# A change to a kernel

A Trainium2 kernel in raw Bass. Each change is traced through the code before it is run; then its result is given, and at the end why.

## The inputs

From the reference program:

~~~python
D_MODEL = 1024
BATCH = 1
SEQ = 256
DEPTH = 2
N_MIXERS = 4
D_FF = 2816
MEM_LEN = 256
X_HEADS = 4
X_HEAD_DIM = 128
X_WIDTH = X_HEADS * X_HEAD_DIM
POOL_WINDOWS = (2, 4, 8, 16)
POOL_GROUPS = len(POOL_WINDOWS)
POOL_GROUP_DIM = D_MODEL // POOL_GROUPS
DIFF_HEAD_DIM = 64
DIFF_HEADS = D_MODEL // (2 * DIFF_HEAD_DIM)
DIFF_QK = DIFF_HEADS * 2 * DIFF_HEAD_DIM
DIFF_V = DIFF_HEADS * 2 * DIFF_HEAD_DIM
Q_BLOCK = 128
MLSTM_HEADS = 4
MLSTM_HEAD_DIM = D_MODEL // MLSTM_HEADS
MLSTM_CONV = 4
MLSTM_CHUNK = 64
GLA_HEADS = 4
GLA_KEY_DIM = D_MODEL // 2 // GLA_HEADS
GLA_VALUE_DIM = D_MODEL // GLA_HEADS
GLA_GATE_RANK = 16
GLA_TAU = 16.0
GLA_CHUNK = 64
NORM_EPS = 1e-6
SUBLN_EPS = 1e-5
POOL_IN = D_MODEL + X_WIDTH
DIFF_IN = 2 * DIFF_QK + DIFF_V + X_WIDTH
MLSTM_IN = 4 * D_MODEL + 2 * MLSTM_HEADS + X_WIDTH
GLA_IN = 2 * GLA_HEADS * GLA_KEY_DIM + 2 * D_MODEL + GLA_GATE_RANK + X_WIDTH
MIX_OUT = D_MODEL + X_WIDTH
DEPTH_2 = 1
N_MEM = 256
NEG_INF = -1e30
def setup_inputs(seed=0):
    out = dict(first_inputs(seed))
    for name, value in second_inputs(seed + 1).items():
        if name != "x":
            out[name + "_2"] = value
    return out
def setup_inputs(seed=0):
    import zlib
    import numpy as np
    out = dict(_drawn_inputs(seed))
    spreads = {}
    factors = {'mem_norm_g': 5.274, 'diff_norm_g': 3.784}
    for name, (base, spread) in spreads.items():
        noise = np.random.default_rng([zlib.crc32(name.encode()), seed]).standard_normal(out[name].shape)
        drawn = base * np.exp(spread * noise) if base else spread * noise
        out[name] = __import__('jax').numpy.asarray(drawn.astype(out[name].dtype))
    for name, factor in factors.items():
        out[name] = (out[name] * factor).astype(out[name].dtype)
    return out
~~~

## The kernel

This version passes the check below. Parts that the changes do not touch are left out, as marked.

~~~python
import math
from contextlib import ExitStack
import numpy as np
import concourse.bass as bass
from concourse import mybir
F32 = mybir.dt.float32
F32R = mybir.dt.float32r
ALU = mybir.AluOpType
ACT = mybir.ActivationFunctionType
AX = mybir.AxisListType
P = 128
D = 1024
S = 256
KT = D // P
# ... lines 15 to 19 left out
RING = 3
# ... lines 21 to 31 left out
GAIN = {name: KT * n for n, name in enumerate(GAINS)}
DIFF_G = KT * len(GAINS)
N_VECS = DIFF_G + 1
TABLES = {}
# ... lines 36 to 42 left out
def tables():
    t = np.zeros((P, N_TABLES), np.float32)
    def put(name, a):
        at, width = TABLES[name]
# ... lines 47 to 83 left out
class Plan:
# ... lines 85 to 94 left out
        self.stat = 0
# ... lines 96 to 99 left out
        self.y_copied = 0
# ... lines 101 to 106 left out
        self.mem = 0
        self.hn = 0
    def add(self, kind, **k):
        k["kind"] = kind
        self.items.append(k)
        return k
# ... lines 113 to 126 left out
    def statistic(self, of, slot):
        self.add("stat", n=self.stat, of=of, slot=slot)
        self.stat += 1
# ... lines 130 to 138 left out
        it = self.add("prep", gain=gain, resid=resid, first=self.acts, acts_free=self.acts_users,
                      x_new=self.x_new, y=self.y, y_chunk=self.y_chunk, x_turned=self.x_turned, n=self.stat,
                      double=double, wait=wait)
# ... lines 142 to 210 left out
    def project(self, source, col, dest, at, of="x"):
# ... lines 212 to 215 left out
    def project_tokens(self, source, col, dest, at, of="x"):
        for k_half in range(2):
            self.chunk("rows_half", (*source, "half", (k_half, col)), e=self.e, k_half=k_half, dest=dest, at=at,
                       of=of, acts=self.acts if of == "x" else self.mem, free=self.bank_free(2))
# ... lines 220 to 306 left out
        self.pl, self.units, self.which = pl, units, which
        self.squared = self.normed = self.split = 0
# ... lines 309 to 324 left out
def make_plan():
    pl = Plan()
# ... lines 327 to 331 left out
        pl.draining = True
        for step in steps:
            assert step() != "blocked"
        pl.draining = False
# ... lines 336 to 363 left out
    pl.draining = True
    while next(ticks, "end") != "end":
        pass
    pl.draining = False
# ... lines 368 to 376 left out
        pl.tile_at[t] = pl.mixed
# ... lines 378 to 396 left out
    for name, pair in (("q", 0), ("k", 0), ("q", 1), ("v", 0), ("k", 1), ("q", 2), ("k", 2), ("q", 3), ("k", 3),
                       ("v", 2)):
        mine = heads[2 * pair:2 * pair + 2]
        if name == "v":
            pl.project_tokens(w, 2 * D + pair * COLS, "v", pair * COLS)
            pl.ready_v(heads[2 * pair:2 * pair + 4])
        else:
            pl.project(w, {"q": 0, "k": D}[name] + pair * COLS, name, 2 * pair)
# ... lines 405 to 414 left out
    pl.ffn("ffn_w_up", "ffn_w_down", (1, 1), [
        lambda: pl.add("load_mem2_tok", c=pl.c),
        lambda: mem_stat(1),
        lambda: pl.spread("mem")])
    pl.prep("both", 0.5, pl.last_down, double=True)
    w = ("w_in_2", 0)
    moba = [unit_of(h, shape=CAUSAL, table="mask", scale=64 ** -0.5, q=("q", h // 2), k=("k", h // 2),
                    rows=(64 * (h % 2), 64 * (h % 2) + 64), v=("v", 64 * h), v_width=64, out="mix",
                    tile=h // 2, out_row=64 * (h % 2)) for h in range(8)]
    ret = [unit_of(h, shape=CAUSAL, table="decay", scale=1.0, q=("k", 4 + h // 2), k=("k", 6 + h // 2),
                   rows=(64 * (h % 2), 64 * (h % 2) + 64), v=("v", 512 + h * P), out="obuf") for h in range(4)]
    ticks = pl.ticks(moba[0:4] + ret + moba[4:8])
    norms = HeadNorms(pl, ret, "ret")
    pl.project(w, 0, "q", 0)
    pl.spread("x")
    pl.project(w, 512, "k", 0)
    pl.rope("q", 0, "moba", pl.read - 1)
    pl.project(w, 1536, "k", 4)
    pl.rope("k", 0, "moba", pl.read - 1)
    pl.ready(moba[0:4])
    pl.project(w, 1792, "k", 6)
    pl.rope("k", 4, "ret", pl.read - 1)
# ... lines 437 to 447 left out
    pl.add("gate_silu", read=pl.read - 1, at=0)
# ... lines 449 to 451 left out
    pl.add("gate_silu", read=pl.read - 1, at=2)
# ... lines 453 to 499 left out
def lay_out_chunk(inputs, source, out):
    name, idx, how, at = source
# ... lines 502 to 509 left out
        out.reshape(P, 4, 512)[...] = v.transpose(1, 0, 2)
    elif how == "cols":
        v = w.reshape(KT, P, -1)[:, :, at:at + COLS].transpose(1, 0, 2)
        out.reshape(P, KT, COLS)[...] = v
    elif how == "rows":
        v = w[2 * P * at:2 * P * (at + 1)].reshape(2, P, D).transpose(1, 0, 2)
        out.reshape(P, 2, D)[...] = v
    else:
        out.reshape(P, 8, COLS)[...] = w.reshape(8, P, COLS).transpose(1, 0, 2)
def build(nc, A, plan):
    items = plan.items
    N = plan.c
    assert len(plan.chunks) == N
    with ExitStack() as ctx:
        def sb(name, shape, dt=F32):
            return ctx.enter_context(nc.sbuf_tensor(name, shape, dt))
        def sem(name):
            return ctx.enter_context(nc.semaphore(name))
        raw = sb("raw", [P, RAW, CHUNK])
        w_hi = sb("w_hi", [P, RING, CHUNK], F32R)
        w_lo = sb("w_lo", [P, RING, CHUNK], F32R)
        x = sb("x_res", [P, 2, D])
        acts_h = sb("acts_h", [P, KT, S], F32R)
        acts_l = sb("acts_l", [P, KT, S], F32R)
        mix_h = sb("mix_h", [P, 12, S], F32R)
        mix_l = sb("mix_l", [P, 12, S], F32R)
        mem_k = sb("mem_k", [P, KT, S])
        mem_v = sb("mem_v", [P, 2, D])
        work = sb("work", [P, 3 * KT * S])
        obuf = sb("obuf", [P, KT, S])
        sq = sb("sq", [P, KT, S])
        four = sb("four", [P, 4, 512])
# ... lines 542 to 548 stand in the diff
        both_g = sb("both_g", [P, KT])
        tabs = sb("tabs", [P, N_TABLES])
        q_t = work[:, 0:KT * S].rearrange("p (k t) -> p k t", t=S)
        k_t = work[:, KT * S:2 * KT * S].rearrange("p (k t) -> p k t", t=S)
# ... lines 553 to 556 left out
        mem_tok = v_t
# ... lines 558 to 562 left out
        dests = {"q": q_t, "k": k_t, "xq": xq, "rg": xq, "mem_k": mem_k[:]}
        tok_dests = {"v": v_t, "mem_v": mem_v[:]}
        mem_sources = {"mem": k_t, "mem2": obuf[:]}
        mem_base = {"mem": MEM_TILE, "mem2": 4}
# ... lines 567 to 569 left out
        rotated = sq[:, 4:6, :]
        unread = [sq[:, 2 * b:2 * b + 2, :].rearrange("p a b -> p (a b)") for b in range(4)]
        p_slots = [four[:, 0, :], four[:, 1, :], sq[:, 6:8, :].rearrange("p a b -> p (a b)")]
# ... lines 573 to 581 stand in the diff
        lam_prod = masked[:, 1, 0:128].rearrange("p (a b) -> p a b", a=2)
        def table(name):
            at, width = TABLES[name]
            return tabs[:, at:at + width]
        def gain_col(name, kt):
            if name == "both":
                return both_g[:, kt:kt + 1]
            at = GAIN[name] + kt
            return vecs[:, at:at + 1]
        eps_col = {0: table("eps")[:, 0:1], 1: table("eps")[:, 1:2]}
        ident, ones = table("ident"), table("ones")
        acc_bank = [ctx.enter_context(nc.psum_tensor(f"acc{b}", [P, 512], F32)) for b in range(4)]
        prod_bank = [ctx.enter_context(nc.psum_tensor(f"prod{b}", [P, 512], F32)) for b in range(2)]
        aux = ctx.enter_context(nc.psum_tensor("aux", [P, 512], F32))
        o_bank = ctx.enter_context(nc.psum_tensor("o_bank", [P, 2, S], F32))
        acc = [b[:] for b in acc_bank]
        prod_flat = [b[:] for b in prod_bank]
        prod = [b[:].rearrange("p (a b) -> p a b", a=2) for b in prod_bank]
        score = acc[0:2]
        p_turned = acc[2:4]
# ... lines 602 to 606 left out
        lam_loaded = sem("lam_loaded")
        mem_loaded = sem("mem_loaded")
        mem_tok_loaded = sem("mem_tok_loaded")
        gain_row_loaded = sem("gain_row_loaded")
        hi_done = sem("hi_done")
        lo_done = sem("lo_done")
        chunk_used = sem("chunk_used")
# ... lines 614 to 625 left out
        mem_hi = sem("mem_hi")
        mem_lo = sem("mem_lo")
        y_squared = sem("y_squared")
# ... lines 629 to 636 stand in the diff
        score_done = sem("score_done")
        decayed = sem("decayed")
        max_done = sem("max_done")
# ... lines 640 to 657 left out
        by_name = {"acts_lo": acts_lo, "y_copied": y_copied, "exp_done": exp_done, "decayed": decayed,
# ... lines 659 to 678 left out
        def _(sp):
            weights = A["weights"]
            sp.dma_start(vecs[:], A["vecs"]).then_inc(vecs_loaded, 16)
            sp.dma_start(q_t[:, 0:4], A["x_t"][:, 0:4]).then_inc(xt_loaded[0], 16)
            sp.dma_start(raw[:, 0], weights[0]).then_inc(raw_loaded[0], 16)
            sp.dma_start(q_t[:, 4:8], A["x_t"][:, 4:8]).then_inc(xt_loaded[1], 16)
            sp.dma_start(raw[:, 1], weights[1]).then_inc(raw_loaded[1], 16)
            sp.dma_start(x[:], A["x"]).then_inc(x_loaded, 16)
            sp.dma_start(tabs[:], A["tabs"]).then_inc(tabs_loaded, 16)
# ... lines 688 to 698 left out
            for b in range(4):
                t, cols = piece(b)
                sp.wait_ge(x_new, first + b + 1)
                sp.dma_start(A["out"][:, t, cols], x[:, t, cols]).then_inc(stored, 16)
# ... lines 703 to 716 stand in the diff
                    pool.wait_ge(mixed, it["mixed"])
                    pool.dma_start(obuf[:], A["mem2_t"]).then_inc(mem_loaded, 16)
                elif kind == "second_squares":
                    pool.wait_ge(xf_done, 4)
                    pool.dma_start(grow[:], A["gain_rows"][1]).then_inc(gain_row_loaded, 16)
                elif kind == "post_sums" and it["row"] < 3:
                    pool.wait_ge(y_copied, it["y_copied"] + 4)
                    pool.dma_start(grow[:], A["gain_rows"][it["row"] + 1]).then_inc(gain_row_loaded, 16)
        @block.tensor
        def _(pe):
            seen = {"x": 0, "mem": 0, "mem2": 0}
            pending = []
            def column_passes(out, slot, a, moving_hi, moving_lo, first, last):
                wh, wl = w_hi[:, slot, a:a + P], w_lo[:, slot, a:a + P]
# ... lines 731 to 733 left out
            def token_passes(out, slot, a, still_hi, still_lo, first, last):
                wh, wl = w_hi[:, slot, a:a + 512], w_lo[:, slot, a:a + 512]
# ... lines 736 to 738 left out
            def operand(of):
                if of == "x":
                    return acts_lo, acts_h, acts_l, 0
                return mem_lo, mix_h, mix_l, mem_base[of]
# ... lines 743 to 763 left out
            def columns_chunk(it):
                ready, hi, lo, base = operand(it["of"])
                slot, bank = it["c"] % RING, prod[it["e"] % 2]
# ... lines 767 to 776 left out
                mm.then_inc(chunk_used, 1)
            def tokens_chunk(it):
                of = it["of"]
                ready, hi, lo, base = operand(of)
                slot, k_half = it["c"] % RING, it["k_half"]
# ... lines 782 to 797 left out
                mm.then_inc(chunk_used, 1)
            def down_chunk(it):
                slot = it["c"] % RING
                for b in range(4):
# ... lines 802 to 807 left out
                    if b == 3:
                        mm.then_inc(chunk_used, 1)
# ... lines 810 to 819 left out
            def group_chunk(it):
                pe.wait_ge(acts_lo, it["acts"])
                for g in range(4):
# ... lines 823 to 831 left out
                    mm.then_inc(group_done if g < 3 else chunk_used, 1)
# ... lines 833 to 901 left out
            for it in items:
# ... lines 903 to 936 left out
                elif kind == "spread":
                    pe.wait_ge(rstd_done, it["stat"])
                    reader(pe, it["aux_reader"])
                    for t in range(2):
                        mm = pe.matmul(aux[:, t * P:(t + 1) * P], rstd[it["slot"]][:, t:t + 1].broadcast_to([P, P]),
# ... lines 942 to 945 left out
                elif kind == "rope":
                    pe.wait_ge(prod_read, it["read"])
                    reader(pe, it["aux_reader"])
                    pe.matmul(aux[:], table("perm_" + it["which"]),
                              dests[it["dest"]][:, it["at"]:it["at"] + 2, :].rearrange("p a b -> p (a b)"),
# ... lines 951 to 957 left out
        def _(act):
            state = {"split": 0, "target": RING}
            def split(c):
                act.wait_ge(raw_loaded[c % RAW], 16 * (c // RAW + 1))
                if c >= RING:
                    act.wait_ge(chunk_used, c - RING + 1)
                act.copy(w_hi[:, c % RING], raw[:, c % RAW]).then_inc(hi_done, 1)
            def flush(upto=None):
                upto = state["target"] if upto is None else upto
# ... lines 967 to 975 stand in the diff
                    kt = 2 * bank + i
                    act.activation(acts_h[:, kt], acc[bank][:, i * S:(i + 1) * S], ACT.Copy,
                                   scale=gain_col(it["gain"], kt)).then_inc(acts_hi, 1)
            act.wait_ge(vecs_loaded, 16)
            for it in items:
                kind = it["kind"]
                if kind in ("up", "cols", "rows_half", "down", "group"):
                    flush()
                    if kind == "up" and it["k_half"]:
                        act.wait_ge(rstd_done, it["stat"])
                        for t in range(2):
                            if t:
                                act.wait_ge(chunk_used, it["c"] + 1)
# ... lines 989 to 993 left out
                            act.activation(gate_s[:, t], prod_flat[(it["e"] + t) % 2][:, 0:S], ACT.Silu,
                                           scale=rstd["x"][:, t:t + 1]).then_inc(silu_done, 1)
                    elif kind == "group":
                        for g in range(4):
                            if g < 3:
                                act.wait_ge(group_done, g + 1)
                            else:
                                act.wait_ge(chunk_used, it["c"] + 1)
                            for half in range(2):
                                act.activation(mix_h[:, 2 * g + half], prod[(it["e"] + g) % 2][:, half], ACT.Copy,
                                               scale=gain_col("pool_scale", 2 * g + half)).then_inc(mix_hi, 1)
                    state["target"] = it["c"] + 1 + RING
# ... lines 1006 to 1010 left out
                elif kind == "first_prep":
                    for kt in range(KT):
                        act.wait_ge(xt_loaded[kt // 4], 16)
                        act.activation(acts_h[:, kt], q_t[:, kt], ACT.Copy, scale=gain_col(it["gain"], kt)
                                       ).then_inc(acts_hi, 1)
                        if kt == 3:
                            flush(1)
                    flush(2)
# ... lines 1019 to 1025 stand in the diff
                    flush(state["target"] - 1)
                    act.wait_ge(chunk_used, it["acts_free"])
                    act.wait_ge(acts_lo, it["first"])
# ... lines 1029 to 1041 stand in the diff
                elif kind == "second_squares":
# ... lines 1043 to 1049 stand in the diff
                    for b in range(4):
                        if b < 3:
# ... lines 1052 to 1063 stand in the diff
                    if it["users"]:
                        act.wait_ge(chunk_used, it["users"])
# ... lines 1066 to 1074 stand in the diff
                elif kind == "tick":
                    if it["T"] and it["T"][0]["table"] != "decay":
                        unit, j = it["T"]
# ... lines 1078 to 1084 left out
                    if it["S"] and it["S"][0]["table"] != "decay":
# ... lines 1086 to 1089 left out
                        for t, (at, width) in enumerate(unit["shape"]):
                            ins = act.activation(p_slots[j % 3][:, at:at + width], src[:, at:at + width], ACT.Exp,
                                                 bias=small[:, j % 3, 2 + t:3 + t], scale=unit["scale"],
                                                 accum_out=small[:, j % 3, 4 + t:5 + t])
                        ins.then_inc(exp_done, 1)
# ... lines 1095 to 1104 left out
                elif kind == "pool_split":
                    act.wait_ge(chunk_used, it["acts_free"])
# ... lines 1107 to 1110 left out
                elif kind == "head_squares":
# ... lines 1112 to 1114 left out
                    act.activation(hn_sq, obuf[:, 2 * pair:2 * pair + 2], ACT.Square).then_inc(hn_squared, 1)
                elif kind == "head_norm":
                    act.wait_ge(aux_done, it["aux"] + 1)
                    act.activation(hn_root.rearrange("p a b -> p (a b)"), aux[:], ACT.Sqrt,
                                   bias=eps_col[1 if it["which"] == "diff" else 0],
                                   scale=1.0 / P).then_inc(hn_rooted, 1)
# ... lines 1121 to 1125 left out
                elif kind == "gate_silu":
                    act.wait_ge(prod_read, it["read"])
                    act.activation(xq[:, it["at"]:it["at"] + 2], xq[:, it["at"]:it["at"] + 2],
                                   ACT.Silu).then_inc(gated, 1)
                elif kind == "lambda":
                    act.wait_ge(lam_part, 1)
# ... lines 1132 to 1138 stand in the diff
                                  ALU.subtract).then_inc(lo_done, 1)
            def flush(upto=None):
                upto = state["target"] if upto is None else upto
                while state["split"] < min(upto, N):
                    split(state["split"])
                    state["split"] += 1
            def own(ins):
# ... lines 1146 to 1156 stand in the diff
                    kt = 2 * bank + i
                    dve.scalar_tensor_tensor(out=acts_l[:, kt], in0=acc[bank][:, i * S:(i + 1) * S],
                                             scalar=gain_col(it["gain"], kt), in1=acts_h[:, kt].bitcast(F32),
                                             op0=ALU.mult, op1=ALU.subtract).then_inc(acts_lo, 1)
            def add_piece(it, b):
                t, cols = piece(b)
                if it["resid"] == "post":
                    dve.scalar_tensor_tensor(out=x[:, t, cols], in0=ybuf[:, t, cols], scalar=rstd["y"][:, t:t + 1],
                                             in1=x[:, t, cols], op0=ALU.mult, op1=ALU.add).then_inc(x_new, 1)
# ... lines 1166 to 1168 left out
                else:
                    dve.wait_ge(chunk_used, it["y_chunk"])
                dve.scalar_tensor_tensor(out=x[:, t, cols], in0=acc[b], scalar=it["resid"], in1=x[:, t, cols],
                                         op0=ALU.mult, op1=ALU.add).then_inc(x_new, 1)
            def weights(it):
# ... lines 1174 to 1176 left out
                if unit["table"] == "decay":
# ... lines 1178 to 1180 left out
                    dve.tensor_tensor(p[:, 0:S], score[j % 2][:, 0:S], d, ALU.mult)
                    dve.tensor_tensor(p[:, S:S + P], score[j % 2][:, S:S + P], d[:, 0:P],
                                      ALU.mult).then_inc(decayed, 1)
                else:
                    dve.wait_ge(exp_done, unit["max_n"][comp])
                    own(dve.reciprocal(small[:, j % 3, 6:8], small[:, j % 3, 4:6]))
                    if comp == 0:
                        for t, (at, width) in enumerate(unit["shape"]):
                            ins = dve.tensor_scalar(p[:, at:at + width], p[:, at:at + width],
                                                    small[:, j % 3, 6 + t:7 + t], None, ALU.mult)
                        if last:
                            ins.then_inc(weights_done, 1)
                        else:
                            own(ins)
                    else:
                        own(dve.tensor_scalar(small[:, j % 3, 6:8], small[:, j % 3, 6:8], lam[:, 8:9], None,
                                              ALU.mult))
                        for t, (at, width) in enumerate(unit["shape"]):
                            ins = dve.scalar_tensor_tensor(
# ... lines 1200 to 1202 left out
                        ins.then_inc(weights_done, 1)
            def tick(it):
                if it["S"] and it["S"][0]["table"] != "decay":
# ... lines 1206 to 1208 left out
                    if unit["shape"] is not FULL:
                        slope = 1.0 if unit["slope"] is None else unit["slope"] / unit["scale"]
                        own(dve.scalar_tensor_tensor(out=masked[:, j % 2, :], in0=table(unit["table"]), scalar=slope,
                                                     in1=src[:, 0:384], op0=ALU.mult, op1=ALU.add))
                        src = masked[:, j % 2, :]
                    for t, (at, width) in enumerate(unit["shape"]):
                        ins = dve.tensor_reduce(small[:, j % 3, t:t + 1], src[:, at:at + width], AX.X, ALU.max,
                                                negate=True)
                    own(ins)
                    dve.tensor_scalar(small[:, j % 3, 2:4], small[:, j % 3, 0:2], unit["scale"], None,
                                      ALU.mult).then_inc(max_done, 1)
                if it["V"] and it["V"][0]["out"] == "mix":
# ... lines 1221 to 1223 left out
                    for n in range(unit["out_tiles"]):
                        ins = dve.tensor_tensor(mix_l[r0:r1, unit["tile"] + n], o_bank[r0:r1, n],
                                                mix_h[r0:r1, unit["tile"] + n].bitcast(F32), ALU.subtract)
                        ins.then_inc(mixed, 1)
            dve.wait_ge(vecs_loaded, 16)
            own(dve.tensor_tensor(both_g[:], vecs[:, GAIN["final_norm_g"]:GAIN["final_norm_g"] + KT],
                                  vecs[:, GAIN["g_pre_mix"]:GAIN["g_pre_mix"] + KT], ALU.mult))
            for it in items:
                kind = it["kind"]
                if kind in ("up", "cols", "rows_half", "down", "group"):
                    flush()
# ... lines 1235 to 1240 stand in the diff
                                dve.wait_ge(aux_done, it["turned"])
                            dve.scalar_tensor_tensor(
                                out=mid_tok[m % 2][:, t], in0=prod_flat[(it["e"] + t) % 2][:, S:2 * S],
# ... lines 1244 to 1249 stand in the diff
                            else:
                                dve.wait_ge(half_done, it["half"])
                            dve.tensor_scalar(tok_dests[it["dest"]][:, t, it["at"]:it["at"] + 512],
                                              prod_flat[(it["e"] + t) % 2],
                                              rstd["x" if it["of"] == "x" else "mem"][:, t:t + 1], None,
                                              ALU.mult).then_inc(prod_read, 1)
                    elif kind == "cols":
                        dve.wait_ge(rb_done, it["rb"])
                        dve.wait_ge(chunk_used, c + 1)
                        if it["dest"] == "u":
                            out = padded[:, it["at"]:it["at"] + 2, PAD:PAD + S]
                        else:
                            out = dests[it["dest"]][:, it["at"]:it["at"] + 2]
                        dve.tensor_tensor(out, prod[it["e"] % 2],
                                          bcast(rb_of["x" if it["of"] == "x" else "mem"], 2),
                                          ALU.mult).then_inc(prod_read, 1)
                    elif kind == "group":
                        for g in range(4):
                            for half in range(2):
                                tile = 2 * g + half
                                dve.wait_ge(mix_hi, it["mix_hi"] + 2 * g + 2)
                                dve.scalar_tensor_tensor(
                                    out=mix_l[:, tile], in0=prod[(it["e"] + g) % 2][:, half],
                                    scalar=gain_col("pool_scale", tile), in1=mix_h[:, tile].bitcast(F32),
                                    op0=ALU.mult, op1=ALU.subtract).then_inc(mixed, 1)
                    state["target"] = c + 1 + RING
# ... lines 1276 to 1282 left out
                elif kind == "first_prep":
                    for kt in range(KT):
                        dve.wait_ge(acts_hi, kt + 1)
                        dve.scalar_tensor_tensor(out=acts_l[:, kt], in0=q_t[:, kt], scalar=gain_col(it["gain"], kt),
                                                 in1=acts_h[:, kt].bitcast(F32), op0=ALU.mult, op1=ALU.subtract
                                                 ).then_inc(acts_lo, 1)
                        if kt == 3:
                            flush(1)
# ... lines 1291 to 1296 stand in the diff
                        lo_pair(it, 1)
                    else:
                        for b in range(3):
                            add_piece(it, b)
                        lo_pair(it, 0)
# ... lines 1302 to 1308 stand in the diff
                    dve.wait_ge(gain_row_loaded, 16)
                    dve.wait_ge(x_turned, it["x_turned"])
                    for b in range(4):
                        t, cols = piece(b)
                        dve.tensor_tensor(x[:, t, cols], x[:, t, cols], grow[:, cols], ALU.mult).then_inc(xf_done, 1)
                elif kind == "post_sums":
                    dve.wait_ge(gain_row_loaded, 16 * (it["row"] + 1))
                    for b in range(4):
                        t, cols = piece(b)
                        dve.wait_ge(y_squared, it["y_copied"] + b + 1)
                        dve.tensor_tensor(ybuf[:, t, cols], acc[b], grow[:, cols], ALU.mult).then_inc(y_copied, 1)
                elif kind == "mem_prep":
                    for n, (kt, tile) in enumerate(zip(it["kts"], it["tiles"])):
                        dve.wait_ge(mem_hi, it["first"] + n + 1)
                        dve.scalar_tensor_tensor(out=mix_l[:, tile], in0=mem_sources[it["source"]][:, kt],
# ... lines 1324 to 1349 stand in the diff
                                                 scalar=rstd["y"][:, t:t + 1], in1=x[:, t, cols], op0=ALU.mult,
                                                 op1=ALU.add).then_inc(x_new, 1)
                elif kind == "lambda":
                    dve.wait_ge(lam_loaded, 16)
                    own(dve.tensor_tensor(lam_prod, lamb[:, :, 0], lamb[:, :, 1], ALU.mult))
                    dve.tensor_reduce(lam[:, 0:2], lam_prod, AX.X, ALU.add).then_inc(lam_part, 1)
                    dve.wait_ge(lam_part, 2)
                    own(dve.tensor_tensor(lam[:, 4:5], lam[:, 3:4], lam[:, 2:3], ALU.subtract))
                    own(dve.tensor_scalar(lam[:, 8:9], lam[:, 4:5], -LAM_INIT, None, ALU.add))
                    own(dve.tensor_scalar(lam[:, 9:10], vecs[:, DIFF_G:DIFF_G + 1], 1.0 - LAM_INIT, None,
                                          ALU.mult))
# ... lines 1361 to 1364 left out
                elif kind == "rope":
                    dve.wait_ge(aux_done, it["aux"] + 1)
                    t = dests[it["dest"]][:, it["at"]:it["at"] + 2]
                    rot = rotated
                    own(dve.tensor_tensor(rot, aux[:].rearrange("p (a b) -> p a b", a=2),
                                          bcast(table("sin_" + it["which"]), 2), ALU.mult))
                    own(dve.tensor_tensor(t, t, bcast(table("cos_" + it["which"]), 2), ALU.mult))
                    dve.tensor_tensor(t, t, rot, ALU.add).then_inc(roped, 1)
# ... lines 1373 to 1403 left out
                elif kind == "head_norm":
# ... lines 1405 to 1409 left out
                    if it["which"] == "diff":
                        dve.scalar_tensor_tensor(out=hn_on, in0=src, scalar=lam[:, 9:10], in1=r, op0=ALU.mult,
                                                 op1=ALU.mult).then_inc(hn_scaled, 1)
# ... lines 1413 to 1420 left out
                        tile = HN_TILE[it["which"]] + 2 * pair + n
# ... lines 1422 to 1424 left out
def number(plan):
    plan.score_reader, plan.o_reader, plan.squares = {}, {}, {}
    aux_reader = None
    late_readers = []
    n = dict(acc_turned=0, decay=0, o_copied=0, rope=0, max=0, turned=0, o_hi=0, mix_hi=0, mixed=0, hn=0, half=0,
             row=0, squared=0)
    last_stat = {}
    mid_aux = {}
    spreads = [it for it in plan.items if it["kind"] == "spread"]
    for it in plan.items:
        kind = it["kind"]
        if kind == "tick":
            if it["S"]:
                unit, comp, j = it["S"]
                if unit["table"] != "decay":
                    n["max"] += 1
                    unit.setdefault("max_n", {})[comp] = n["max"]
                    plan.score_reader[j] = ("exp_done", n["max"])
                else:
                    n["decay"] += 1
                    unit["d"] = n["decay"]
                    plan.score_reader[j] = ("decayed", n["decay"])
                if j in plan.late_steps:
                    late_readers = late_readers[-1:] + [plan.score_reader[j]]
# ... lines 1449 to 1455 left out
            if it["V"]:
                unit = it["V"][0]
                if unit["out"] == "mix":
# ... lines 1459 to 1461 left out
                    plan.o_reader[unit["u"]] = ("mixed", n["mixed"])
                else:
                    n["o_copied"] += 1
                    plan.o_reader[unit["u"]] = ("o_copied", n["o_copied"])
        elif kind == "stat":
# ... lines 1467 to 1472 stand in the diff
        elif kind == "turn_mid":
            mid_aux[it["m"]] = it["aux"] + 1
            it["aux_reader"], aux_reader = aux_reader, ("mid_lo", it["m"] + 1)
# ... lines 1476 to 1482 left out
        elif kind == "post_sums":
            n["row"] += 1
            it["row"] = n["row"]
# ... lines 1486 to 1500 left out
        elif kind == "cols":
            slot = "x" if it["of"] == "x" else "mem"
            it["rb"] = next(s["n"] + 1 for s in spreads if s["slot"] == slot and s["stat"] >= last_stat[slot])
        elif kind == "down":
            it["t"] = n["acc_turned"]
        if kind in ("up", "rows_half"):
# ... lines 1507 to 1514 stand in the diff
        if kind in ("cols", "rows_half", "group", "up"):
            it["late_readers"], late_readers = late_readers, []
    assert n["mixed"] == plan.mixed
def kernel(**inputs):
# ... lines 1519 to 1521 left out
    plan = make_plan()
    number(plan)
    weights = np.empty((plan.c, P, CHUNK), np.float32)
    for n, source in enumerate(plan.chunks):
        lay_out_chunk(inputs, source, weights[n])
# ... lines 1527 to 1535 left out
    rows = np.ascontiguousarray(np.broadcast_to(rows[:, None, :], (4, P, D)))
    arrays = {"x_t": features_first(inputs["x"]), "x": tokens_first(inputs["x"]),
              "mem_t": features_first(inputs["mem"]), "mem": tokens_first(inputs["mem"]),
# ... lines 1539 to 1542 left out
    A = {k: nc.dram_tensor(f"in_{k}_dram", a.shape, F32, kind="ExternalInput").ap() for k, a in arrays.items()}
    A["out"] = nc.dram_tensor("out_dram", (P, 2, D), F32, kind="ExternalOutput").ap()
# ... lines 1545 to 1548 left out
~~~

## The check

Each version is built for the chip and then run in the instruction-level simulator with its race detector on. The run must end, and the outputs must be finite and agree with the reference within bounds. A version can fail by a data race, a semaphore race, a deadlock, NaN or inf, wrong values, a read of memory that it has not written, or a refusal by the build. The simulator fills memory that was never written with NaN and refuses most reads of bytes that still belong to an earlier tile.

## Change 1, to the kernel above

~~~diff
--- before.py
+++ after.py
@@ -542,7 +542,7 @@
         masked = sb("masked", [P, 2, 384])
         grow = sb("grow", [P, D])
         rb = sb("rb", [P, 2, S])
-        stats = sb("stats", [P, 16])
+        stats = sb("stats", [P, 22])
         small = sb("small", [P, 3, 8])
         lam = sb("lam", [P, 12])
         vecs = sb("vecs", [P, N_VECS])
@@ -573,9 +573,10 @@
         pt_slots = [four[:, 2, :], four[:, 3, :]]
         gate_s = four[:, 0, :].rearrange("p (t f) -> p t f", t=2)
         mid_tok = [four[:, 1 + n, :].rearrange("p (t f) -> p t f", t=2) for n in range(2)]
-        ss = stats[:, 0:4].rearrange("p (t h) -> p t h", t=2)
+        ss = [stats[:, at:at + 4].rearrange("p (t h) -> p t h", t=2) for at in (0, 18)]
         ms = stats[:, 4:6]
         root = stats[:, 6:8]
+        minus_half = stats[:, 16:18]
         rstd = {"x": stats[:, 8:10], "mem": stats[:, 10:12], "one": stats[:, 12:14], "y": stats[:, 14:16]}
         rb_of = {"x": rb[:, 0], "mem": rb[:, 1]}
         lamb = masked[:, 0, 0:256].rearrange("p (a b c) -> p a b c", a=2, b=2)
@@ -629,8 +630,7 @@
         y_copied = sem("y_copied")
         xf_done = sem("xf_done")
         squared = sem("squared")
-        ms_done = sem("ms_done")
-        rooted = sem("rooted")
+        pool_step = sem("pool_step")
         rstd_done = sem("rstd_done")
         rb_done = sem("rb_done")
         aux_done = sem("aux_done")
@@ -703,14 +703,39 @@
             sp.wait_ge(stored, 64)
         @block.gpsimd
         def _(pool):
-            pool.wait_ge(chunk_used, 1)
-            pool.dma_start(lamb, A["lambda"]).then_inc(lam_loaded, 16)
-            pool.dma_start(k_t, A["mem_t"]).then_inc(mem_loaded, 16)
-            pool.dma_start(mem_tok, A["mem"]).then_inc(mem_tok_loaded, 16)
-            pool.dma_start(grow[:], A["gain_rows"][0]).then_inc(gain_row_loaded, 16)
+            state = {"own": 0}
+            def own(ins):
+                ins.then_inc(pool_step, 1)
+                state["own"] += 1
+                pool.wait_ge(pool_step, state["own"])
+            def statistic(it):
+                n, r = it["n"], rstd[it["slot"]]
+                if it["of"] == "y":
+                    pool.wait_ge(y_squared, it["y_squared"])
+                else:
+                    pool.wait_ge(squared, plan.squares[n])
+                own(pool.tensor_tensor(ms, ss[n % 2][:, :, 0], ss[n % 2][:, :, 1], ALU.add))
+                if it["of"] == "xf":
+                    own(pool.tensor_tensor(ms, ms, rstd["one"], ALU.mult))
+                    own(pool.tensor_tensor(ms, ms, rstd["one"], ALU.mult))
+                own(pool.tensor_scalar(root, ms, 1.0 / D, 1e-6, ALU.mult, ALU.add))
+                if it["of"] == "xf":
+                    own(pool.tensor_tensor(root, root, minus_half, ALU.pow))
+                    pool.tensor_tensor(r, root, rstd["one"], ALU.mult).then_inc(rstd_done, 1)
+                else:
+                    pool.tensor_tensor(r, root, minus_half, ALU.pow).then_inc(rstd_done, 1)
+            own(pool.memset(minus_half, -0.5))
             for it in items:
                 kind = it["kind"]
-                if kind == "load_mem2_tok":
+                if kind == "stat":
+                    statistic(it)
+                    if it["n"] == 0:
+                        pool.wait_ge(chunk_used, 1)
+                        pool.dma_start(lamb, A["lambda"]).then_inc(lam_loaded, 16)
+                        pool.dma_start(k_t, A["mem_t"]).then_inc(mem_loaded, 16)
+                        pool.dma_start(mem_tok, A["mem"]).then_inc(mem_tok_loaded, 16)
+                        pool.dma_start(grow[:], A["gain_rows"][0]).then_inc(gain_row_loaded, 16)
+                elif kind == "load_mem2_tok":
                     pool.wait_ge(chunk_used, it["c"])
                     pool.dma_start(mem_tok, A["mem2"]).then_inc(mem_tok_loaded, 16)
                 elif kind == "load_mem2":
@@ -967,9 +992,11 @@
                 while state["split"] < min(upto, N):
                     split(state["split"])
                     state["split"] += 1
-            def square(source, b):
+            def square(source, b, n):
                 t, cols = piece(b)
-                return act.activation(unread[b], source, ACT.Square, accum_out=ss[:, t, b // 2:b // 2 + 1])
+                if b == 0 and n >= 2:
+                    act.wait_ge(rstd_done, n - 1)
+                return act.activation(unread[b], source, ACT.Square, accum_out=ss[n % 2][:, t, b // 2:b // 2 + 1])
             def acts_pair(it, bank):
                 act.wait_ge(x_turned, it["x_turned"] + bank + 1)
                 for i in range(2):
@@ -1019,7 +1046,7 @@
                     act.wait_ge(x_loaded, 16)
                     for b in range(4):
                         t, cols = piece(b)
-                        ins = square(x[:, t, cols], b)
+                        ins = square(x[:, t, cols], b, 0)
                     ins.then_inc(squared, 1)
                     act.wait_ge(tabs_loaded, 16)
                 elif kind == "prep":
@@ -1029,13 +1056,13 @@
                     for b in (0, 1):
                         act.wait_ge(x_new, it["x_new"] + b + 1)
                         t, cols = piece(b)
-                        square(x[:, t, cols], b)
+                        square(x[:, t, cols], b, it["n"])
                     acts_pair(it, 0)
                     acts_pair(it, 1)
                     for b in (2, 3):
                         act.wait_ge(x_new, it["x_new"] + b + 1)
                         t, cols = piece(b)
-                        ins = square(x[:, t, cols], b)
+                        ins = square(x[:, t, cols], b, it["n"])
                     ins.then_inc(squared, 1)
                     acts_pair(it, 2)
                     acts_pair(it, 3)
@@ -1043,7 +1070,7 @@
                     for b in range(4):
                         act.wait_ge(xf_done, b + 1)
                         t, cols = piece(b)
-                        ins = square(x[:, t, cols], b)
+                        ins = square(x[:, t, cols], b, it["n"])
                     ins.then_inc(squared, 1)
                 elif kind == "post_sums":
                     flush(state["target"] - 1)
@@ -1052,12 +1079,12 @@
                             act.wait_ge(acc_done, it["y"] + b - 2)
                         else:
                             act.wait_ge(chunk_used, it["y_chunk"])
-                        square(acc[b], b).then_inc(y_squared, 1)
+                        square(acc[b], b, it["n"]).then_inc(y_squared, 1)
                 elif kind == "mem_squares":
                     act.wait_ge(mem_tok_loaded, 16 * (it["which"] + 1))
                     for b in range(4):
                         t, cols = piece(b)
-                        ins = square(mem_tok[:, t, cols], b)
+                        ins = square(mem_tok[:, t, cols], b, it["n"])
                     ins.then_inc(squared, 1)
                 elif kind == "mem_prep":
                     act.wait_ge(mem_loaded, 16 if it["source"] == "mem" else 32)
@@ -1066,9 +1093,6 @@
                     for kt, tile in zip(it["kts"], it["tiles"]):
                         act.activation(mix_h[:, tile], mem_sources[it["source"]][:, kt], ACT.Copy,
                                        scale=gain_col(it["gain"], kt)).then_inc(mem_hi, 1)
-                elif kind == "stat":
-                    act.wait_ge(ms_done, it["n"] + 1)
-                    act.activation(root, ms, ACT.Sqrt, bias=eps_col[0], scale=1.0 / D).then_inc(rooted, 1)
                 elif kind == "spread":
                     act.wait_ge(aux_done, it["aux"] + 1)
                     act.copy(rb_of[it["slot"]], aux[:, 0:S]).then_inc(rb_done, 1)
@@ -1132,7 +1156,7 @@
                     act.activation(lam[:, 2:4], lam[:, 0:2], ACT.Exp).then_inc(lam_part, 1)
         @block.vector
         def _(dve):
-            state = {"split": 0, "target": RING, "own": 0, "ms": 0}
+            state = {"split": 0, "target": RING, "own": 0}
             def split(c):
                 dve.wait_ge(hi_done, c + 1)
                 dve.tensor_tensor(w_lo[:, c % RING], raw[:, c % RAW], w_hi[:, c % RING].bitcast(F32),
@@ -1146,11 +1170,6 @@
                 ins.then_inc(dve_step, 1)
                 state["own"] += 1
                 dve.wait_ge(dve_step, state["own"])
-            def mean_square(n):
-                if plan.squares[n]:
-                    dve.wait_ge(squared, plan.squares[n])
-                dve.tensor_tensor(ms, ss[:, :, 0], ss[:, :, 1], ALU.add).then_inc(ms_done, 1)
-                state["ms"] = n + 1
             def lo_pair(it, bank):
                 dve.wait_ge(acts_hi, it["first"] + 2 * bank + 2)
                 for i in range(2):
@@ -1235,6 +1254,7 @@
                     c = it["c"]
                     if kind == "up" and it["k_half"]:
                         m = it["m"]
+                        dve.wait_ge(rstd_done, it["stat"])
                         for t in range(2):
                             dve.wait_ge(silu_done, 2 * m + t + 1)
                             if m >= 2 and t == 0:
@@ -1244,6 +1264,7 @@
                                 scalar=rstd["x"][:, t:t + 1], in1=gate_s[:, t], op0=ALU.mult, op1=ALU.mult
                             ).then_inc(mid_done, 1)
                     elif kind == "rows_half" and it["k_half"]:
+                        dve.wait_ge(rstd_done, it["stat"])
                         for t in range(2):
                             if t:
                                 dve.wait_ge(chunk_used, c + 1)
@@ -1291,6 +1312,7 @@
                     flush(2)
                 elif kind == "prep":
                     if it["resid"] == "post":
+                        dve.wait_ge(rstd_done, it["n"])
                         for b in range(4):
                             add_piece(it, b)
                         lo_pair(it, 0)
@@ -1302,7 +1324,6 @@
                         lo_pair(it, 1)
                         add_piece(it, 3)
                     flush(state["target"] - 1)
-                    mean_square(it["n"])
                     lo_pair(it, 2)
                     lo_pair(it, 3)
                 elif kind == "second_squares":
@@ -1324,26 +1345,14 @@
                                                  scalar=gain_col(it["gain"], kt), in1=mix_h[:, tile].bitcast(F32),
                                                  op0=ALU.mult, op1=ALU.subtract).then_inc(mem_lo, 1)
                 elif kind == "stat":
-                    r = rstd[it["slot"]]
                     if it["of"] == "xf":
-                        dve.wait_ge(squared, plan.squares[it["n"]])
-                        own(dve.tensor_tensor(ms, ss[:, :, 0], ss[:, :, 1], ALU.add))
-                        own(dve.tensor_tensor(ms, ms, rstd["one"], ALU.mult))
-                        dve.tensor_tensor(ms, ms, rstd["one"], ALU.mult).then_inc(ms_done, 1)
-                        dve.wait_ge(rooted, it["n"] + 1)
-                        own(dve.reciprocal(r, root))
-                        dve.tensor_tensor(r, r, rstd["one"], ALU.mult).then_inc(rstd_done, 1)
-                        dve.wait_ge(rstd_done, it["n"] + 1)
+                        dve.wait_ge(xf_done, 4)
+                        dve.wait_ge(rstd_done, it["n"])
                         for t in range(2):
                             ins = dve.tensor_scalar(x[:, t], x[:, t], rstd["one"][:, t:t + 1], None, ALU.mult)
                         own(ins)
-                    else:
-                        if state["ms"] <= it["n"]:
-                            mean_square(it["n"])
-                        dve.wait_ge(rooted, it["n"] + 1)
-                        dve.reciprocal(r, root).then_inc(rstd_done, 1)
-                        dve.wait_ge(rstd_done, it["n"] + 1)
                 elif kind == "store":
+                    dve.wait_ge(rstd_done, plan.stat)
                     for b in range(4):
                         t, cols = piece(b)
                         dve.scalar_tensor_tensor(out=x[:, t, cols], in0=ybuf[:, t, cols],
@@ -1467,6 +1476,8 @@
             last_stat[it["slot"]] = it["n"] + 1
             if it["of"] != "y":
                 n["squared"] += 1
+            else:
+                it["y_squared"] = 4 * n["row"]
             plan.squares[it["n"]] = n["squared"] if it["of"] != "y" else None
         elif kind == "spread":
             it["aux_reader"], aux_reader = aux_reader, ("rb_done", it["n"] + 1)
@@ -1507,8 +1518,8 @@
             if it["k_half"]:
                 n["half"] += 1
                 it["half"] = n["half"]
+            it["stat"] = last_stat["x" if it["of"] == "x" else "mem"]
             if kind == "up":
-                it["stat"] = last_stat["x"]
                 if it["k_half"] and it["m"] >= 2:
                     it["turned"] = mid_aux[it["m"] - 2]
         it["late_readers"] = []
~~~

### Trace

1. Hunks in order.
- `stats` grows from [P, 16] to [P, 22].
- `ss` becomes two [P, 2, 2] views, at columns 0:4 and 18:22. `minus_half` is columns 16:18.
- `ms_done` and `rooted` go, and `pool_step` comes.
- The Pool program gains `own`, `statistic` and a memset. Its first four DMAs move behind stat 0.
- ACT: `square` takes `n`, picks `ss[n % 2]`, and waits on `rstd_done` at b == 0. The five kinds of squares items pass n. The `stat` branch (Sqrt) goes.
- DVE: `mean_square` goes. Waits on `rstd_done` are added in up, rows_half, post prep, xf stat and store. The `stat` branch keeps only the scaling of `x` for xf.
- `number`: `y_squared` is set on y stats, and `stat` now also on rows_half.

2. Bytes of `stats`. Views are 0:4, 4:6, 6:8, 8:16, 16:18 and 18:22. They are disjoint and end at 22. Growth is 24 bytes per partition.

3. Operands on Pool. `ms`, `root`, `ss`, `rstd` and `minus_half` are all SBUF, fp32, [P, 2], so the bar on PSUM for GpSimd is not met. `ss[..][:, :, 0]` is [P, 2] with step 2. The Trainium skill does not say whether `ALU.pow` is accepted in `tensor_tensor` on this engine. No printed line refuses it.

4. Arithmetic. Old: 1/sqrt(ms/D + eps). New: (ms/D + 1e-6)^-0.5, with a positive base. For xf, ms is multiplied twice by `one`, and the result once more by `one`, as before. Values agree in form.

5. Pool chaining. Is `rstd["one"]` finished when the xf stat reads it? The pow that writes it has only `then_inc(rstd_done, 1)`. The next statistic begins with `own(...)` on the `ms` add, and that instruction runs behind the pow. "GPSIMD Engine Reference" says each core starts instruction N+1 after its share of N, so completion of the add on all eight cores implies completion of the pow. The multiply by `one` follows that wait. The same `own` covers `root` being overwritten while the earlier pow reads it, and the memset has its own wait.

6. `ss` reuse. Stat 0 uses slot 0, stat 1 slot 1. Stat 2 writes slot 0 after `rstd_done >= 1`, when stat 0 is complete. A middle case, n = 7: slot 1, wait for 6, so stats 0 to 5 are complete, stat 5 included. Reuse is closed by `act.wait_ge(rstd_done, n - 1)`. The additions of `n` to second_squares, post_sums and mem_squares items are in lines left out; only prep's `n=self.stat` is printed.

7. Counts. A y stat waits for 4 * row; the post_sums item raises `row` first and ACT increments `y_squared` four times, so row 1 gives 4 and row 3 gives 12. Post prep has n = the stat about to be made, and `rstd_done >= n` covers the y stat n - 1. Store waits for `plan.stat`, the total.

8. Cycle through Pool? Stat 0 needs `squared >= 1`, which needs only loads by SP, that of `x` among them. Then `chunk_used >= 1` needs chunk 0, which needs the first activations and raw chunk 0, both loaded by SP. Later DMA items stand in the same item order as on the other engines, and ACT's new wait asks only for stats two back. No cycle appears in the printed lines.

9. Old `rstd` values overwritten early? For slot x, DVE's readers come before that prep's `x_new` increments. ACT waits on these before its squares, and Pool waits on `squared`. ACT's Silu readers precede the squares in its FIFO, and PE's spread reader is passed through `aux_done` on ACT. For y, the next `y_squared` lies behind matmuls that depend on the x written with the old value.

10. Waits that went with the removed DVE code. The xf stat formerly opened with `dve.wait_ge(squared, plan.squares[it["n"]])`, then waited on `rooted`. Both stood before `dve.tensor_scalar(x[:, t], x[:, t], rstd["one"]...)`, which writes `x` in place. What now keeps that write behind ACT's reads of `x`?

11. The readers: ACT in second_squares runs, for b in 0..3, `act.wait_ge(xf_done, b + 1)` and `square(x[:, t, cols], b, it["n"])`; after b = 3 it increments `squared`. The pieces cover all of `x`, since `ss[n % 2][:, t, b // 2]` gives two halves for each t.

12. The writer: DVE in second_squares multiplies `x` by `grow` and raises `xf_done` to 4. Its xf stat then waits `xf_done >= 4`, which are its own increments and say nothing of ACT. It also waits `rstd_done >= n`. With the xf stat numbered n, that count covers stats 0 to n - 1, the last being the one that made `one`. The squares of that stat were taken before the `grow` multiply, in prep. Stat n, which does wait for the second squares through `squared`, would bring the count to n + 1, and DVE does not ask for it.

13. By hand, at the point where `xf_done` reaches 4 and `rstd_done` is n: ACT is now allowed to start square b = 3, and may still be in b = 2. DVE is allowed to start `x[:, 0]`, then `x[:, 1]`. The two sets overlap in every piece, and no semaphore goes from ACT's second squares to DVE before the write.

14. Could another DVE item between second_squares and the xf stat carry an order? The item order inside the double prep is in lines left out. A `cols` item of x there would wait on `rb_done`, whose spread needs a stat that DVE formerly had to compute first, so the old kernel places the xf stat before such projections. A plain stat item now makes DVE wait for nothing. ACT's own `rstd_done` wait orders Pool before ACT, not ACT before DVE. The suspicion stands.

15. Effect on values: a late square would read `x` already scaled by `one`, giving a wrong but finite sum. That depends on timing, whereas the missing order is there on every schedule.

16. Remaining places. Rope writing `rotated` in `sq` after ACT's dump into `unread` comes after `cols`, which waits on `rb_done` raised by ACT after its squares. Up and rows_half have new `rstd_done` waits before reading `rstd`. The store has its wait too.

17. Weighing: allocation, slot parity, counts and Pool chaining hold. The one fault found is the dropped `squared` wait before DVE scales `x` in place while ACT squares it. The forecast is that the race detector reports unordered access to `x_res` between ACT's second squares and DVE's `tensor_scalar`. The remaining doubt is the legality of pow on Pool and the unseen item fields.

Verdict before the run: it fails with a data race (chance of passing: 9 in 100).

### Result

The version failed with a data race.

~~~text
RaceCondition: Single-core race (core 0)
WRITE(x_res) without proper synchronization with prior op READ(x_res) which is Activation instruction #533, but this WRITE is only synchronized with Activation instructions through #532.
Prior Instruction I-9822 : ACT Activation wait:S[rstd_done]>=8 out=[dt.float32@sq_set:[[2048, 128], [1, 512]], dt.float32@stats_set+18:[[22, 128], [1, 1]]] in=[dt.float32@x_res_set:[[2048, 128], [1, 512]], 0, 1, 0] func=ActivationFunctionType.Square 
Current Instruction I-11704 : DVE TensorScalarPtr wait:S[rstd_done]>=9 out=[dt.float32@x_res_set:[[2048, 128], [1, 1024]]] in=[dt.float32@x_res_set:[[2048, 128], [1, 1024]], dt.float32@stats_set+12:[[22, 128], [1, 1]]] op0=AluOpType.mult reverse0=False op1=AluOpType.bypass reverse1=False apply_transpose=False is_tensor_scalar_addr=False is_scalar_tensor_tensor=False is_tensor_tensor_scan=False negate_second_output=False 
~~~

## Trying a fix

Steps 10 to 13 found this fault. The read is ACT #533, second_squares at b = 0 with n = 9 (`rstd_done` 8, `stats` column 18); the write is DVE's `x[:, 0]` scaling after `rstd_done` 9. The xf branch needs its `squared` wait back.

~~~diff
--- before.py
+++ after.py
@@ -1348,4 +1348,5 @@
                     if it["of"] == "xf":
                         dve.wait_ge(xf_done, 4)
+                        dve.wait_ge(squared, plan.squares[it["n"]])
                         dve.wait_ge(rstd_done, it["n"])
                         for t in range(2):
~~~

ACT raises `squared` after its fourth square, so the restored count puts all four reads of `x` before either scaling write. No cycle arises: ACT needs `xf_done`, already raised by DVE, and `rstd_done` 8 from an earlier Pool stat. The count comes from `plan.squares`, which Pool also uses. The risk left is a similar lost order in the items after stat 9, which the first stop may have hidden; the printed ones appear covered. Chance of passing: 88 in 100.

The patched version failed with a data race.

~~~text
RaceCondition: Single-core race (core 0)
READ(work) without proper synchronization with prior op WRITE(work) which is DVE instruction #961, but this READ is only synchronized with DVE instructions through #960.
Prior Instruction I-12298 : DVE TensorTensor wait:S[y_squared]>=9 out=[dt.float32@work_set+4096:[[6144, 128], [1, 512]]] in=[dt.float32@acc0_set:[[512, 128], [1, 512]], dt.float32@grow_set:[[1024, 128], [1, 512]]] op=AluOpType.mult  update:S[y_copied]++1
[cut]
~~~

### A second try, on top of the first

The first fault is gone; another that it hid now shows. The message is cut before its reader. DVE #961, after `y_squared` 9, is the `ybuf` write of post_sums row 3 at b = 0. The likely reader is DVE's store. Before the change, `ms_done` and `rooted` led from DVE through ACT back to DVE and confirmed that write. Now Pool's y stat waits only for `y_squared`, which ACT raises without DVE, so `rstd_done` does not order it; deleting `mean_square` set this off. Rows 1 and 2 are covered because Pool waits for `y_copied` before its DMA, under `it["row"] < 3`, ahead of the stat. Row 3 is not. A repair can make DVE wait for its own `y_copied` increments; at the end of post_sums it covers every later `ybuf` reader with a printed field.

~~~diff
--- before.py
+++ after.py
@@ -1339,4 +1339,5 @@
                         dve.wait_ge(y_squared, it["y_copied"] + b + 1)
                         dve.tensor_tensor(ybuf[:, t, cols], acc[b], grow[:, cols], ALU.mult).then_inc(y_copied, 1)
+                    dve.wait_ge(y_copied, it["y_copied"] + 4)
                 elif kind == "mem_prep":
                     for n, (kt, tile) in enumerate(zip(it["kts"], it["tiles"])):
~~~

Each row adds four to `y_copied`, so row 3 waits for 12, and all four `ybuf` writes have landed before store reads them. DVE waits only on work that it has already issued, and Pool already uses the same count, so no cycle arises. The store's reads of `x` are ordered through `x_new`, ACT's squares and Pool's stat. What remains is a fault in the store or in left-out lines. Chance of passing: 91 in 100.

The patched version passed the check.

The run confirms that both races are gone in the simulator; the patched version was not run on a chip. The patch cures them with completion waits; DVE gives up running on past each row before its `ybuf` writes land. Rows 1 and 2 appear already ordered by Pool, so no run shows that they need it. The first try's "the printed ones appear covered" was false: row 3's `ybuf` writes were not.

## Why change 1 failed

The deciding rule comes from the messages and the code: an overwrite needs a wait that reaches every earlier reader on another engine, and a read needs a wait or, on the same engine, a wait or an explicit drain, that reaches its writer's completion.

Before the change, DVE's `squared` and `rooted` waits held the scaling of `x` behind ACT's reads. For the `ybuf` writes, the round trip through ACT's Sqrt did it: `ms_done` came from a DVE instruction behind them, and `rooted` brought that completion back to DVE. Once the sums ran on Pool, that return path was lost.

A chip run could be harmed (not run). The Trainium skill's "The Big Picture" states that engines run independently and that unsynchronised access to one memory is a real hazard; a late square would sum already scaled values.

The trace in hindsight. The forecast was right. Steps 10 to 13 decided it: the removed waits were listed, and `xf_done` was seen to be DVE's own count. Step 13 names b = 2 and b = 3 as possibly open; the message names b = 0, which is equally unordered.

Step 16, "The store has its wait too", closes too much, and step 17 leaves the second fault out. The store's wait covers `rstd["y"]`, but not the completion of DVE's last `ybuf` writes. The run after the first patch stopped at a read of the first of those writes. The message is cut before its reader; that the store is the reader is inferred from row 3 being the last row.

Steps 12 and 14 lean on left-out item order. The patched version settles the `pow` doubt of step 3 for the build and simulator.

To carry over. When a computation moves from one engine to another, list each wait the old engine loses, and check that its later writes over bytes that other engines read are still ordered by a count that the earlier readers' completion leads to, and that its reads of its own results still follow a wait or an explicit drain for their completion.
